# A change to a kernel

A Trainium2 kernel in Tile. Each change is traced through the code before it is run; then its result is given, and at the end why.

## The inputs

From the reference program:

~~~python
D_MODEL = 1024
BATCH = 1
SEQ = 256
DEPTH = 1
HEAD_DIM = 64
NSA_KV_GROUPS = 2
NSA_HEADS = (D_MODEL // 2) // HEAD_DIM
NSA_HPG = NSA_HEADS // NSA_KV_GROUPS
NSA_WIDTH = NSA_HEADS * HEAD_DIM
NSA_BRANCHES = 3
CMP_BLOCK = 32
CMP_STRIDE = 16
CMP_HIDDEN = 256
SEL_BLOCK = 64
SEL_TOPN = 16
WINDOW = 512
DIFF_QK_DIM = 64
DIFF_V_DIM = 2 * DIFF_QK_DIM
DIFF_HEADS = (D_MODEL - NSA_WIDTH) // DIFF_V_DIM
DIFF_WIDTH = DIFF_HEADS * DIFF_V_DIM
MIX_WIDTH = NSA_WIDTH + DIFF_WIDTH
N_ATTN_HEADS = NSA_HEADS + DIFF_HEADS
OFF_NSA_KV = NSA_WIDTH
OFF_NSA_GATE = OFF_NSA_KV + NSA_BRANCHES * 2 * NSA_KV_GROUPS * HEAD_DIM
OFF_DIFF_Q = OFF_NSA_GATE + NSA_HEADS * NSA_BRANCHES
OFF_DIFF_K = OFF_DIFF_Q + DIFF_HEADS * 2 * DIFF_QK_DIM
OFF_DIFF_V = OFF_DIFF_K + DIFF_HEADS * 2 * DIFF_QK_DIM
IN_COLS = OFF_DIFF_V + DIFF_WIDTH
REL_BUCKETS = 32
REL_MAX_DIST = 128
PEER_HEADS = 8
PEER_NKEYS = 128
PEER_EXPERTS = PEER_NKEYS ** 2
PEER_TOPK = 16
PEER_QDIM = 256
QBLOCK = 128
def setup_inputs(seed: int = 0) -> dict:
    key = jax.random.key(seed)
    ks = jax.random.split(key, 22)
    f32 = jnp.float32
    L, D = DEPTH, D_MODEL
    def nrm(k, shape, sd):
        return sd * jax.random.normal(k, shape, f32)
    return {
        'x': nrm(ks[0], (BATCH, SEQ, D), 1.0),
        'c': nrm(ks[1], (BATCH, D), 1.0),
        'rel_bias': nrm(ks[2], (REL_BUCKETS, N_ATTN_HEADS), 0.5),
        'ada_w': nrm(ks[3], (L, D, 6 * D), 0.5 * D ** -0.5),
        'ada_b': nrm(ks[4], (L, 6 * D), 0.02),
        'norm1_g': 1.0 + nrm(ks[5], (L, D), 0.02),
        'norm2_g': 1.0 + nrm(ks[6], (L, D), 0.02),
        'w_in': nrm(ks[7], (L, D, IN_COLS), D ** -0.5),
        'w_out': nrm(ks[8], (L, MIX_WIDTH, D), MIX_WIDTH ** -0.5),
        'cmp_pos': nrm(ks[9], (L, 2, CMP_BLOCK, HEAD_DIM), 0.02),
        'cmp_w1': nrm(ks[10], (L, 2, CMP_BLOCK * HEAD_DIM, CMP_HIDDEN), (CMP_BLOCK * HEAD_DIM) ** -0.5),
        'cmp_w2': nrm(ks[11], (L, 2, CMP_HIDDEN, HEAD_DIM), CMP_HIDDEN ** -0.5),
        'lam_q1': nrm(ks[12], (L, DIFF_QK_DIM), 0.1),
        'lam_k1': nrm(ks[13], (L, DIFF_QK_DIM), 0.1),
        'lam_q2': nrm(ks[14], (L, DIFF_QK_DIM), 0.1),
        'lam_k2': nrm(ks[15], (L, DIFF_QK_DIM), 0.1),
        'diff_subln_g': 1.0 + nrm(ks[16], (L, DIFF_V_DIM), 0.02),
        'peer_wq': nrm(ks[17], (L, D, PEER_HEADS * PEER_QDIM), D ** -0.5),
        'peer_sub_keys': nrm(ks[18], (L, 2, PEER_NKEYS, PEER_QDIM // 2), (PEER_QDIM // 2) ** -0.5),
        'peer_u': nrm(ks[19], (L, PEER_EXPERTS, D), D ** -0.5),
        'peer_v': nrm(ks[20], (L, PEER_EXPERTS, D), 1.0),
        'final_g': 1.0 + nrm(ks[21], (D,), 0.02),
    }
def setup_inputs(seed=0):
    import zlib
    import numpy as np
    out = dict(_drawn_inputs(seed))
    spreads = {}
    factors = {'norm1_g': 4.566,
     'cmp_pos': 22.009,
     'lam_q1': 2.972,
     'lam_q2': 21.916,
     'diff_subln_g': 19.554,
     'final_g': 7.544,
     'norm2_g': 3.745}
    for name, (base, spread) in spreads.items():
        noise = np.random.default_rng([zlib.crc32(name.encode()), seed]).standard_normal(out[name].shape)
        drawn = base * np.exp(spread * noise) if base else spread * noise
        out[name] = __import__('jax').numpy.asarray(drawn.astype(out[name].dtype))
    for name, factor in factors.items():
        out[name] = (out[name] * factor).astype(out[name].dtype)
    return out
~~~

## The kernel

This version passes the check below. Parts that the changes do not touch are left out, as marked.

~~~python
import math
from contextlib import ExitStack
import numpy as np
import concourse.bacc as bacc
import concourse.bass as bass
import concourse.tile as tile
from concourse import mybir
from concourse._compat import with_exitstack
from concourse.bass_utils import run_bass_kernel_spmd
from concourse.masks import make_identity
F32 = mybir.dt.float32
F32R = mybir.dt.float32r
BF16 = mybir.dt.bfloat16
F16 = mybir.dt.float16
U32 = mybir.dt.uint32
I32 = mybir.dt.int32
AF = mybir.ActivationFunctionType
ALU = mybir.AluOpType
AX = mybir.AxisListType
PSUM = bass.MemoryType.PSUM
P = 128
D = 1024
CHUNKS = "dq3 q0 ck dq0 dk0 q2 dk1 cv k0 dk2 dq2 q3 k1 dk3 dq1 q1".split()
ORDER = """
# ... lines 25 to 32 left out
KD = 8
T = 256
EPS = 1e-6
NEG = -1e30
LAM_INIT = 0.8 - 0.6 * math.exp(0.0)
NCMP = 15
PH = 8
TK = 16
NT = 8
LAST = 3
@with_exitstack
def block_kernel(ctx: ExitStack, tc: tile.TileContext, I, out):
    nc = tc.nc
    V, S, G, PE = nc.vector, nc.scalar, nc.gpsimd, nc.tensor
    keep = ctx.enter_context(tc.tile_pool(name="keep", bufs=1))
    raw_pool = ctx.enter_context(tc.tile_pool(name="raw", bufs=5))
    hl_pool = ctx.enter_context(tc.tile_pool(name="hl", bufs=3))
    dram = ctx.enter_context(tc.tile_pool(name="dram", bufs=1, space=bass.MemoryType.DRAM))
    def load(src, n=D, pool=None, name="raw", **kw):
        t = (pool or raw_pool).tile([P, D], F32, name=name, **kw)
        nc.sync.dma_start(t[:, :n], src)
        return t
    def split(src, hi, lo, eng=None):
        S.copy(hi, src)
        return (eng or V).tensor_sub(lo, src, hi.bitcast(F32))
    def split_tile(t, n=D, eng=None):
        hi = hl_pool.tile([P, D], F32R, name="w_hi")
        lo = hl_pool.tile([P, D], F32R, name="w_lo")
        split(t[:, :n], hi[:, :n], lo[:, :n], eng)
        return hi, lo
    def load_split(src, n=D, eng=None, first=False):
        if first:
            with tc.high_priority(offset=None if first is True else first):
                return split_tile(load(src, n), n, eng)
        return split_tile(load(src, n), n, eng)
    def mm3(ps, w, m, start, stop):
        PE.matmul(ps, w[0], m[0], start=start, stop=False)
        PE.matmul(ps, w[0], m[1], start=False, stop=False)
        PE.matmul(ps, w[1], m[0], start=False, stop=stop)
    h2_stack = ExitStack()
    h2_pool = h2_stack.enter_context(tc.tile_pool(name="h2p", bufs=1, side="right"))
    h2all = h2_pool.tile([P, 2, KD, T], F32R, name="h2")
    h2 = (h2all[:, 0], h2all[:, 1])
    h2d = dram.tile([P, 2, KD, T], F32, name="h2d")
    ident = keep.tile([P, P], F32, name="ident")
    make_identity(nc, ident)
    mod = keep.tile([P, 48], F32, name="mod")
    x2d = dram.tile([2, P, D], F32, name="x2d")
    ph1 = ExitStack()
    one = ph1.enter_context(tc.tile_pool(name="one", bufs=1))
    sm = ph1.enter_context(tc.tile_pool(name="sm", bufs=4))
    pst = ph1.enter_context(tc.tile_pool(name="pst", bufs=2, space=PSUM))
    psp = ph1.enter_context(tc.tile_pool(name="psp", bufs=2, space=PSUM))
    early_stack = ExitStack()
    early = early_stack.enter_context(tc.tile_pool(name="early", bufs=1))
    def bank(tag):
        return (pst if tag == "tr" else psp).tile([P, 512], F32, name=tag)
    rms_ones = one.tile([P, P], F32, name="rms_ones")
    V.memset(rms_ones, 1.0 / D)
    eps_t = one.tile([P, 1], F32, name="eps_t")
# ... lines 93 to 95 left out
    c_row = early.tile([1, D], F32, name="c_row")
    nc.sync.dma_start(c_row, I["c"][None, :])
    cond = one.tile([P, D], F32, name="cond")
    xT = one.tile([P, KD, T], F32, name="xT")
    rows = one.tile([P, 65], F32, name="rows")
    nc.scalar.dma_start(rows, I["rows"])
    n1, n2, ada_b, subg = rows[:, 0:8], rows[:, 8:16], rows[:, 16:64], rows[:, 64:65]
    cmpc = one.tile([P, 544], F32, name="cmpc")
    pos = cmpc[:, 0:32].rearrange("p (a b) -> p a b", a=2)
    w2 = cmpc[:, 32:544].rearrange("p (a b c) -> p a b c", a=2, b=2)
    th = early.tile([P, D], F32, name="th")
    def ada_load(ct):
        w = early.tile([P, D], F32, name="adaw", bufs=4)
        nc.sync.dma_start(w, I["ada_w"][ct])
        return w
    def ada_sum(ct, w):
        return V.tensor_tensor_reduce(out=w, in0=w, in1=cond, scale=D / 2, scalar=0.0,
                               op0=ALU.mult, op1=ALU.add, accum_out=mod[:, ct:ct + 1])
    def ada_bias(lo, hi):
        V.tensor_add(mod[:, lo:hi], mod[:, lo:hi], ada_b[:, lo:hi])
    ss = bank("tr")
    sq1 = early.tile([P, KD, T], F32, name="sq1")
    rstd1 = early.tile([P, T], F32, name="rstd1")
    bias = one.tile([P, 12, T], F32, name="bias")
    rowmask = one.tile([P, 1], F32, name="rowmask")
    V.memset(rowmask, 1.0)
    V.memset(rowmask[0:31], 0.0)
    nlam = one.tile([P, 1], F32, name="nlam")
    subs = one.tile([P, 1], F32, name="subs")
    hflat = early.tile([P, 1348], F32, name="small")
# ... lines 126 to 130 left out
    R = 32
    fdr = dram.tile([12, R, 384], F32, name="fdr")
    def late_loads():
        nc.sync.dma_start(cmpc, I["cmp_small"])
        nc.sync.dma_start(hflat[:, 1024:1280], I["lam"].partition_broadcast(P))
        nc.gpsimd.dma_start(fdr, fsb[:, None, :].to_broadcast([12, R, 384]))
    def bias_sum():
        fps = bank("tr")
        PE.matmul(fps[:12, :384], buckets[:, 384:396], buckets[:, 0:384], start=True, stop=True)
        S.copy(fsb, fps[:12, :384])
    def bias_load():
        for a in range(P // R):
            nc.gpsimd.dma_start(bias[a * R:(a + 1) * R],
                                bass.AP(tensor=fdr.tensor, offset=fdr.offset + 127 - a * R,
                                        ap=[[383, R], [384 * R, 12], [1, T]]))
    def lambdas():
        for i in range(2):
            V.tensor_tensor_reduce(out=lj, in0=lam[:, 2 * i], in1=lam[:, 2 * i + 1], scale=1.0, scalar=0.0,
                                   op0=ALU.mult, op1=ALU.add, accum_out=ls[:, i:i + 1])
        S.activation(ls[:, 0:2], ls[:, 0:2], AF.Exp)
        V.tensor_sub(nlam, ls[:, 1:2], ls[:, 0:1])
        V.tensor_scalar_add(nlam, nlam, -LAM_INIT)
        V.tensor_scalar_mul(subs, subg, 1.0 - LAM_INIT)
    def norm_split(x, scale, rstd, shift, hi, lo, pool):
        t = pool.tile([P, T], F32, name="nrm", bufs=2)
        V.scalar_tensor_tensor(t, x, scale, rstd, ALU.mult, ALU.mult)
        S.activation(hi, t, AF.Identity, bias=shift)
        V.scalar_tensor_tensor(lo, t, shift, hi.bitcast(F32), ALU.add, ALU.subtract)
    pend_ada = iter(range(16, 40))
    mark = []
    def more_ada(fence=False):
        ct = next(pend_ada, None)
        if ct is None:
            return
        w = wk.tile([P, D], F32, name="adal", bufs=3)
        nc.sync.dma_start(w, I["ada_w"][ct])
        if fence and mark:
            with tc.issue_after(mark[-1].ins):
                ada_sum(ct, w)
        else:
            ada_sum(ct, w)
    gs = one.tile([P, KD], F32, name="gs")
    h1 = (one.tile([P, KD, T], F32R, name="h1_hi"), one.tile([P, KD, T], F32R, name="h1_lo"))
    pre = []
    wts = {}
    def k_load(k):
        wts[k] = [load(I["w_inK"][k]), load(I["w_inK2"][k])]
        wts[k, "ada"] = [ada_load(k), ada_load(8 + k)]
    def k_prep(k):
# ... lines 180 to 183 left out
        hl = [early.tile([P, D], F32R, name=f"wb{l}", bufs=2) for l in range(2)]
# ... lines 185 to 188 left out
        t = early.tile([P, T], F32, name="nrm", bufs=2)
# ... lines 190 to 193 left out
    def k_mm(k):
        if not pre:
            pre.extend(bank(t) for t in ("mm", "mm", "tr", "tr", "lg", "lg", "o", "o"))
        for i in range(16):
            w, c = (wts[k][0], i * P) if i < 8 else (wts[k][1], (i - 8) * P)
            c = slice(c, c + P)
            mm3(pre[i // 2][:, (i % 2) * T:(i % 2 + 1) * T], (w[0][:, c], w[1][:, c]), (h1[0][:, k], h1[1][:, k]),
                k == 0 and i % 2 == 0, k == KD - 1 and i % 2 == 1)
# ... lines 202 to 233 left out
    wk = ph1.enter_context(tc.tile_pool(name="wk", bufs=2))
    done = set()
    def need(*fs):
        for f in fs:
            if f not in done:
                raise RuntimeError(f"order: {f}")
# ... lines 240 to 257 left out
    ctok = [[wk.tile([P, 512], F32R, name=n, bufs=b).rearrange("p (o b) -> p o b", o=16)
             for n, b in (("e_sb", 8), ("cd", 2))] for kv in range(2)]
    def evac_ctok(kv):
        def f(ps):
            full = wk.tile([P, 512], F32, name="lg_sb", bufs=3).rearrange("p (o b) -> p o b", o=16)
            for g in range(2):
                src = ps[g * 64:(g + 1) * 64].rearrange("p (b o) -> p o b", o=16)
                for half in range(2):
                    pr = slice(64 * half, 64 * half + 64)
                    V.tensor_add(full[pr, :, g * 15:(g + 1) * 15], src[:, :, half:half + 15],
                                 pos[pr, kv, :, None].to_broadcast([64, 16, 15]))
            hi, lo = [x[:, :, 0:30] for x in ctok[kv]]
            return split(full[:, :, 0:30], hi, lo)
        return f
    KH = one.tile([P, 512], F32R, name="KH")
    KL = one.tile([P, 512], F32R, name="KL")
    KC = [one.tile([P, 2, 16], F32R, name=f"KC{l}") for l in range(2)]
    def evac_key(i):
        def f(ps):
            sl = slice(256 * i, 256 * i + 256)
            return split(ps, KH[:, sl], KL[:, sl])
        return f
    def put_query(ps, q):
        S.activation(q[0], ps, AF.Copy, scale=-0.125)
        return V.scalar_tensor_tensor(q[1], ps, -0.125, q[0].bitcast(F32), ALU.mult, ALU.subtract)
    Q = [None] * 4
    def evac_query(i):
        def f(ps):
            Q[i] = [wk.tile([P, T], F32R, name=f"q{i}{l}", bufs=1) for l in range(2)]
            return put_query(ps, Q[i])
        return f
    def qk(q, k, pr, ts, outs):
        for i, (x, y) in enumerate(((0, 0), (0, 1), (1, 0))):
            for out, rhs in zip(outs, k[y]):
                PE.matmul(out, q[x][pr, ts], rhs, start=i == 0, stop=i == 2)
    vst = [one.tile([P, 2, 2, 64], F32, name=f"vst{t}") for t in range(2)]
    gate = [one.tile([P, 24], F32, name=f"gate{t}") for t in range(2)]
    dvt = [None, None]
    def evacA(t, ps):
        pv = ps[:, 0:256].rearrange("p (b g d) -> p b g d", b=2, g=2)
        S.copy(vst[t], pv)
        S.activation(gate[t], ps[:, 256:280], AF.Exp, scale=-1.0)
        V.tensor_scalar_add(gate[t], gate[t], 1.0)
        V.reciprocal(gate[t], gate[t])
        if t == 1:
            done.add("nA")
    def evacB(t, ps):
        dvt[t] = wk.tile([P, 512], F32, name="cd")
        S.copy(dvt[t], ps)
        if t == 1:
            done.add("nB")
    vbd = [one.tile([P, 256], F32, name=f"vbd{g}") for g in range(2)]
    pcz = [one.tile([P, 8, 32], F32, name=f"pcz{t}") for t in range(2)]
    for z in vbd + pcz:
        G.memset(z, 0.0)
    hidT = [one.tile([P, 2, 32], F32, name=f"hidT{kv}") for kv in range(2)]
    def cmp_gen():
        for kv in range(2):
# ... lines 316 to 323 left out
            hd = wk.tile([32, 256], F32, name="hd", bufs=1)
# ... lines 325 to 353 left out
    def logits_softmin(ps, b, lg, e, mcol, scol):
        mark.append(V.tensor_tensor_reduce(out=lg, in0=ps, in1=b, scale=1.0, scalar=3.0e38,
                                           op0=ALU.add, op1=ALU.min, accum_out=mcol))
        S.activation(e, lg, AF.Exp, bias=mcol, scale=-1.0, accum_out=scol)
    def nsa_c(t):
# ... lines 359 to 366 left out
        cl = sm.tile([P, 8, 16], F32, name="cl")[:, :, 0:ncm]
        mc = sm.tile([P, 8], F32, name="mc")
        sc = sm.tile([P, 8], F32, name="sc")
# ... lines 370 to 386 left out
    def nsa_p(g, t):
# ... lines 388 to 392 left out
        mcol = sm.tile([P, 4, 2], F32, name="mcol")
        scol = sm.tile([P, 4, 2], F32, name="scol")
# ... lines 395 to 397 left out
        for h in range(4):
# ... lines 399 to 402 left out
            lg = wk.tile([P, 512], F32, name="lg_sb", bufs=3)
            e = wk.tile([P, 512], F32, name="e_sb", bufs=8)
# ... lines 405 to 411 left out
        rc = sm.tile([P, 4, 2], F32, name="rc")
# ... lines 413 to 428 left out
    def nsa_o(g, t):
# ... lines 430 to 436 left out
        ptc = wk.tile([P, P], F32, name="ptc", bufs=1)
        S.copy(ptc, tp[:, 0:P])
        blocks = [(b, sb) for b in range(2) for sb in range(t + 1)]
        for bi, (b, sb) in enumerate(blocks):
# ... lines 441 to 444 left out
            pt = wk.tile([P, 512], F32, name="pt", bufs=3)
# ... lines 446 to 452 left out
        on = wk.tile([P, T], F32, name="on", bufs=1)
        S.copy(on, o)
        yield
        tp = bank("tr")
        for i in range(2):
            PE.transpose(tp[:, i * P:(i + 1) * P], on[:, i * P:(i + 1) * P], ident)
        split(tp[:, 0:T].rearrange("p (k t) -> p k t", k=2), mixed[0][:, 2 * g:2 * g + 2, ts],
              mixed[1][:, 2 * g:2 * g + 2, ts])
        done.add(("o", g, t))
        yield
    DQ = [None] * 4
    DK = [None] * 4
    p01 = [None] * 4
    def evac_dq(h):
        def f(ps):
            DQ[h] = [wk.tile([P, T], F32R, name=f"dq{l}", bufs=4) for l in range(2)]
            return put_query(ps, DQ[h])
        return f
    def evac_dk(h):
        def f(ps):
            DK[h] = [wk.tile([P, T], F32R, name=f"dk{l}", bufs=4) for l in range(2)]
            return split(ps, DK[h][0], DK[h][1])
        return f
    def diff_soft(h):
        pd = wk.tile([P, 384], F32, name="pd", bufs=4)
        p01[h] = (pd[:, 0:128], pd[:, 128:384])
        mcol = sm.tile([P, 2, 2], F32, name="dm")
        scol = sm.tile([P, 2, 2], F32, name="ds")
        cols = (slice(256, 384), slice(0, 256))
        es = []
        for m in range(2):
            lps = bank("lg")
            e = wk.tile([P, 512], F32, name="e_sb", bufs=8)
            lg = wk.tile([P, 512], F32, name="lg_sb", bufs=3)
            es.append(e)
            pr = slice(64 * m, 64 * m + 64)
            for t in (1, 0):
                qk(DQ[h], [(DK[h][i][pr, :128 * (t + 1)],) for i in range(2)], pr, slice(t * P, (t + 1) * P),
                   (lps[:, cols[t]],))
            yield
            for t in (1, 0):
                sl = cols[t]
                logits_softmin(lps[:, sl], bias[:, 8 + h, 128 * (1 - t):256], lg[:, sl], e[:, sl],
                               mcol[:, m, t:t + 1], scol[:, m, t:t + 1])
            yield
        rc = sm.tile([P, 2, 2], F32, name="drc")
        V.reciprocal(rc, scol)
        V.tensor_scalar_mul(rc[:, 1], rc[:, 1], nlam)
        for t in (1, 0):
            sl = cols[t]
            S.activation(es[1][:, sl], es[1][:, sl], AF.Copy, scale=rc[:, 1, t:t + 1])
            mark.append(V.scalar_tensor_tensor(p01[h][t], es[0][:, sl], rc[:, 0, t:t + 1], es[1][:, sl], ALU.mult, ALU.add))
        done.add(("ds", h))
        yield
    def diff_out(t):
        need(*[("ds", h) for h in range(4)], "nB")
        ops = bank("o")
        pts = []
        for h in range(4):
            tp = bank("tr")
            for sb in range(t + 1):
                PE.transpose(tp[:, sb * P:(sb + 1) * P], p01[h][t][:, sb * P:(sb + 1) * P], ident)
            pt = wk.tile([P, T], F32, name="dpt")
            S.copy(pt[:, :(t + 1) * P], tp[:, :(t + 1) * P])
            pts.append(pt)
            if h % 2:
                yield
                for i in (h - 1, h):
                    for sb in range(t + 1):
                        PE.matmul(ops[:, i * P:(i + 1) * P], pts[i][:, sb * P:(sb + 1) * P],
                                  dvt[sb][:, i * P:(i + 1) * P], start=sb == 0, stop=sb == t)
        yield
        od = wk.tile([P, 512], F32, name="od", bufs=1)
        rd = sm.tile([P, 4], F32, name="rd")
        for h in range(4):
            S.activation(od[:, h * P:(h + 1) * P], ops[:, h * P:(h + 1) * P], AF.Square, accum_out=rd[:, h:h + 1])
        S.activation(rd, rd, AF.Sqrt, bias=eps_t, scale=1.0 / P)
        V.reciprocal(rd, rd)
        mark.append(V.tensor_mul(od.rearrange("p (h d) -> p h d", h=4), ops.rearrange("p (h d) -> p h d", h=4),
                                 rd[:, :, None].to_broadcast([P, 4, P])))
        yield
        ts = slice(t * P, (t + 1) * P)
        tp = bank("tr")
        for h in range(4):
            PE.transpose(tp[:, h * P:(h + 1) * P], od[:, h * P:(h + 1) * P], ident)
        tv = tp.rearrange("p (h t) -> p h t", h=4)
        S.activation(mixed[0][:, 4:8, ts], tv, AF.Copy, scale=subs)
        V.scalar_tensor_tensor(mixed[1][:, 4:8, ts], tv, subs, mixed[0][:, 4:8, ts].bitcast(F32),
                               ALU.mult, ALU.subtract)
        yield
    wo_acc = [None] * 4
    ALLO = [("o", g, t) for g in range(2) for t in range(2)]
    WO = (("mm",), ("mm",), ("lg",), ("lg", "o"))
    def w_out_part(dp, kh, tags):
        if kh == 0:
            need(*ALLO)
            if len(tags) == 1:
                t = bank(tags[0])
                wo_acc[dp] = [t[:, 0:T], t[:, T:2 * T]]
            else:
                wo_acc[dp] = [bank(tag)[:, 0:T] for tag in tags]
        own = len(tags) > 1
        hi, lo = load_split(I["w_out"][dp, kh], D, V if (dp, kh) == (2, 1) else G)
        for n, (a, k) in enumerate((a, k) for a in range(2) for k in range(4)):
            c = slice(k * 256 + a * P, k * 256 + a * P + P)
            mm3(wo_acc[dp][a], (hi[:, c], lo[:, c]), (mixed[0][:, kh * 4 + k], mixed[1][:, kh * 4 + k]),
                kh == 0 and k == 0 and (own or a == 0), kh == 1 and k == 3 and (own or a == 1))
            if n == 3 and (own or kh == 0):
                yield
        yield
    evacs = dict(k=evac_key, c=lambda i: evac_ctok(i), q=evac_query, dq=evac_dq, dk=evac_dk)
    for i, n in enumerate(CHUNKS):
        f = evac_ctok("kv".index(n[1])) if n[0] == "c" else evacs[n[:-1]](int(n[-1]))
        mark.append(f(pre[i // 2][:, (i % 2) * T:(i % 2 + 1) * T]))
    man.close()
    def item(n):
        if n[:2] == "ds":
            return diff_soft(int(n[2]))
        if n[:2] == "do":
            return diff_out(int(n[2]))
        if n == "nA":
            return projN("w_inA", 280, 3, evacA)
        if n == "nB":
            return projN("w_inB", 512, 2, evacB)
        if n == "cmp":
            return cmp_gen()
        h = int(n[1])
        if n[0] == "c":
            return nsa_c(h)
        if n[0] == "p":
            return nsa_p(h, int(n[2]))
        if n[0] == "o":
            return nsa_o(h, int(n[2]))
        if n[0] == "w":
            return w_out_part(h, 0, WO[h])
        raise ValueError(n)
    items = {}
    for n in ORDER:
        if n in ("ada", "adf"):
            more_ada(n == "adf")
        else:
            if n not in items:
                items[n] = item(n)
            next(items[n], None)
    for steps in items.values():
        for _ in steps:
            pass
    for _ in range(24):
        more_ada()
    ada_bias(16, 40)
    gs2 = one.tile([P, KD], F32, name="gs2")
    V.scalar_tensor_tensor(gs2, mod[:, 32:40], 1.0, n2, ALU.add, ALU.mult)
    x2 = xT
    ss = bank("tr")
    sqs = []
    def ss_mm():
        dt, sqt = sqs.pop(0)
        PE.matmul(ss[:, :T], rms_ones, sqt, start=dt == 5, stop=dt == KD - 1)
    for dp in range(4):
        wo = w_out_part(dp, 1, WO[dp])
        for a in range(2):
            next(wo, None)
            dt = 2 * dp + a
            V.scalar_tensor_tensor(x2[:, dt], wo_acc[dp][a], mod[:, 16 + dt:17 + dt], xT[:, dt],
                                   ALU.mult, ALU.add)
            sqt = wk.tile([P, T], F32, name="sqd", bufs=3)
            if dt < KD - 1:
                S.activation(sqt, x2[:, dt], AF.Square)
            else:
                V.tensor_mul(sqt, x2[:, dt], x2[:, dt])
            if dt == 0:
                acc = sqt
            elif dt < 6:
                V.tensor_add(sqt, sqt, acc)
                acc = sqt
                if dt == 5:
                    sqs.append((dt, sqt))
            else:
                sqs.append((dt, sqt))
            if len(sqs) > 2:
                ss_mm()
    while sqs:
        ss_mm()
    rstd2 = one.tile([P, T], F32, name="rstd2")
    S.activation(rstd2, ss[:, :T], AF.Sqrt, bias=eps_t)
    V.reciprocal(rstd2, rstd2)
    for t in range(2):
        xr = wk.tile([P, D], F32, name="adal", bufs=3)
        for half in range(2):
            tp = bank(("mm", "lg")[t])
            for q in range(4):
                PE.transpose(tp[:, q * P:(q + 1) * P], x2[:, half * 4 + q, t * P:(t + 1) * P], ident)
            S.copy(xr[:, half * 512:(half + 1) * 512], tp)
        nc.gpsimd.dma_start(x2d[t], xr)
    for k in range(KD):
        norm_split(x2[:, k], gs2[:, k:k + 1], rstd2, mod[:, 24 + k:25 + k], h2[0][:, k], h2[1][:, k], wk)
    ph1.close()
    GS = 2.0 ** 15
    NJ = 128
    HJ = 72
    st0_pool = ctx.enter_context(tc.tile_pool(name="stash0", bufs=1))
    st = [st0_pool.tile([P, HJ, T], F32, name="st0")]
    SU, SH, SW, SV = 2.0 ** 13, 2.0 ** 8, 2.0 ** -3, 2.0 ** 9
    NCHK = 3 * NJ + 2
    LIM = 2.0 ** 16
    keep2 = ctx.enter_context(tc.tile_pool(name="keep2", bufs=1))
    kT = keep2.tile([P, 2, T, 2], F16, name="kT")
    gT = keep2.tile([P, 2, T, 2], F16, name="gT")
    iota = keep2.tile([P, P], F16, name="iota")
    iota16 = keep2.tile([P, TK], F32, name="iota16")
    chk = keep2.tile([P, NCHK], F32, name="chk")
    V.memset(chk, 0.0)
    bad_flag = keep2.tile([1, 1], I32, name="bad_flag")
    h16 = [keep2.tile([P, KD, T], F16, name=f"h16{l}") for l in range(2)]
    def split16(src, hi, lo, scale, i):
        S.activation(hi, src, AF.Copy, scale=scale)
        V.scalar_tensor_tensor(lo, src, scale, hi, ALU.mult, ALU.subtract, accum_out=chk[:, i:i + 1])
    def load_split16(src, scale, i):
        with tc.high_priority(offset=None):
            t = load(src)
            hl = hl_pool.tile([P, D], F32R, name=("w_hi", "w_lo")[i % 2]).bitcast(F16)
            split16(t, hl[:, 0:D], hl[:, D:2 * D], scale, i)
        return hl[:, 0:D], hl[:, D:2 * D]
    def split_h():
        nc.scalar.dma_start(h2d, h2all.bitcast(F32))
        for k in range(0, KD, 4):
            ks = slice(k, k + 4)
            hs, ls = (x[:, ks].bitcast(F32) for x in h2)
            S.activation(h16[0][:, ks], hs, AF.Copy, scale=SH)
            d = tk.tile([P, 4, T], F32, name="hd", bufs=1)
            V.scalar_tensor_tensor(d, hs, SH, h16[0][:, ks], ALU.mult, ALU.subtract)
            i = 3 * NJ + k // 4
            V.scalar_tensor_tensor(h16[1][:, ks], ls, SH, d, ALU.mult, ALU.add, accum_out=chk[:, i:i + 1])
            yield
    pg = ctx.enter_context(tc.tile_pool(name="pg", bufs=2, space=PSUM))
    ps_u = ExitStack()
    pu = ps_u.enter_context(tc.tile_pool(name="pu", bufs=3, space=PSUM))
    tk_stack = ExitStack()
    tk = tk_stack.enter_context(tc.tile_pool(name="tk", bufs=2))
    tk1 = tk_stack.enter_context(tc.tile_pool(name="tk1", bufs=1))
    act_box = []
    done_j = [0]
    gated = [0]
    def u_step(j, half):
        if half:
            hi, lo = load_split16(I["peer_u"][j], SU, j)
        else:
            hi, lo = load_split(I["peer_u"][j], D, G if alive and j % 3 == 2 else V, True)
        h = h16 if half else h2
        scale = 1.0 / (SU * SH) if half else 1.0
        if j < NJ - 1:
            ps = pu.tile([P, T], F32, name="up")
        else:
            ps = pg.tile([P, NT, P], F32, name="gps").rearrange("p a b -> p (a b)")[:, 0:T]
        for k in range(KD):
            c = slice(k * P, (k + 1) * P)
            mm3(ps, (hi[:, c], lo[:, c]), (h[0][:, k], h[1][:, k]), k == 0, k == KD - 1)
        w, n = st[j // HJ][:, j % HJ], gated[0] if j < HJ else 0
        if n:
            act = act_box[0].tile([P, T], F32, name="act")
            S.activation(act[:, 0:n], ps[:, 0:n], AF.Gelu_apprx_tanh, scale=scale)
            V.tensor_mul(w[:, 0:n], act[:, 0:n], w[:, 0:n])
        if n < T:
            S.activation(w[:, n:T], ps[:, n:T], AF.Gelu_apprx_tanh, scale=scale)
    iota_i = tk1.tile([P, P], I32, name="iota_i")
    G.iota(iota_i, pattern=[[1, P]], base=0, channel_multiplier=0)
    V.tensor_copy(iota, iota_i)
    V.tensor_copy(iota16, iota_i[:, 0:TK])
    sk = tk1.tile([P, 2, P], F32, name="sk")
    nc.scalar.dma_start(sk, I["peer_sub_keys"])
    sv = [tk1.tile([P, 2, PH, TK], F32, name=f"sv{t}") for t in range(2)]
    si = [tk1.tile([P, 2, PH, TK], U32, name=f"si{t}") for t in range(2)]
    best = [tk1.tile([P, PH, TK], F32, name=f"best{t}") for t in range(2)]
    bpos = [tk1.tile([P, PH, TK], U32, name=f"bpos{t}") for t in range(2)]
    def top16(vals, tmp, vout, iout):
        V.max(vout[:, 0:8], vals)
        V.max_index(iout[:, 0:8], vout[:, 0:8], vals)
        V.match_replace(tmp, vout[:, 0:8], vals, -3.0e38)
        V.max(vout[:, 8:16], tmp)
        V.max_index(iout[:, 8:16], vout[:, 8:16], tmp)
    def topk_gen():
        for h in range(PH):
            qs = {}
            def wq(p):
                hi, lo = load_split(I["peer_wq"][2 * h + p], D, G if p else V, True)
                ps = pu.tile([P, T], F32, name="up")
                for k in range(KD):
                    c = slice(k * P, (k + 1) * P)
                    mm3(ps, (hi[:, c], lo[:, c]), (h2[0][:, k], h2[1][:, k]), k == 0, k == KD - 1)
                qs[p] = tk.tile([P, T], F32, name="qT")
                (S.copy if h >= 1 else V.tensor_copy)(qs[p], ps)
            def sub_scores(p):
                sps = pg.tile([P, NT, P], F32, name="gps").rearrange("p a b -> p (a b)")[:, 0:256]
                sps = sps.rearrange("p (a b) -> p a b", a=2)
                for t in range(2):
                    PE.matmul(sps[:, t], qs[p][:, t * P:(t + 1) * P], sk[:, p], start=True, stop=True)
                sub = tk.tile([P, 2, P], F32, name="sub", bufs=4)
                S.copy(sub, sps)
                for t in range(2):
                    tmp = tk.tile([P, P], F32, name="tmp")
                    top16(sub[:, t], tmp, sv[t][:, p, h], si[t][:, p, h])
            for f, p in ((wq, 0), (wq, 1), (sub_scores, 0), (sub_scores, 1)):
                f(p)
                yield
            for t in range(2):
                cand = tk.tile([P, TK, TK], F32, name="cand")
                V.tensor_add(cand, sv[t][:, 0, h, :, None].to_broadcast([P, TK, TK]),
                             sv[t][:, 1, h, None, :].to_broadcast([P, TK, TK]))
                cv = cand.rearrange("p a b -> p (a b)")
                tmp = tk.tile([P, TK * TK], F32, name="tmp2")
                top16(cv, tmp, best[t][:, h], bpos[t][:, h])
                yield
        for t in range(2):
            g = tk.tile([P, PH, TK], F32, name="g", bufs=1)
            V.tensor_sub(g, best[t], best[t][:, :, 0:1].to_broadcast([P, PH, TK]))
            S.activation(g, g, AF.Exp)
            gsum = tk.tile([P, PH], F32, name="gsum")
            V.tensor_reduce(gsum, g, axis=AX.X, op=ALU.add)
            V.reciprocal(gsum, gsum)
            V.tensor_mul(g, g, gsum[:, :, None].to_broadcast([P, PH, TK]))
            yield
            ab = tk.tile([P, 2, PH * TK], F32, name="ab", bufs=1)
            pi = tk.tile([P, PH * TK], U32, name="pi", bufs=1)
            bp = bpos[t].rearrange("p h k -> p (h k)")
            V.tensor_scalar(pi, bp, 4, None, ALU.logical_shift_right)
            V.tensor_copy(ab[:, 0], pi)
            V.tensor_scalar(pi, bp, 15, None, ALU.bitwise_and)
            V.tensor_copy(ab[:, 1], pi)
            sif = tk.tile([P, 2, PH, TK], F32, name="sif", bufs=1)
            V.tensor_copy(sif, si[t])
            ij = tk.tile([P, 2, PH * TK], F32, name="ij", bufs=1)
            yield
            for p in range(2):
                eq = tk.tile([P, PH * TK, TK], BF16, name="eq", bufs=1)
                e4 = eq.rearrange("p (h k) a -> p h k a", h=PH)
                parts = [slice(i * PH // 2, (i + 1) * PH // 2) for i in range(2)]
                flat = [slice(i.start * TK, i.stop * TK) for i in parts]
                n = PH // 2
                for s in flat:
                    V.tensor_tensor(eq[:, s], iota16[:, None, :].to_broadcast([P, n * TK, TK]),
                                    ab[:, p, s, None].to_broadcast([P, n * TK, TK]), ALU.is_equal)
                yield
                for s in parts:
                    V.tensor_mul(e4[:, s], e4[:, s], sif[:, p, s, None, :].to_broadcast([P, n, TK, TK]))
                yield
                for s in flat:
                    V.tensor_reduce(ij[:, p, s], eq[:, s], axis=AX.X, op=ALU.add)
                yield
            for _ in range(9):
                yield
            ts = slice(t * P, (t + 1) * P)
            for n in range(2):
                tps = pg.tile([P, NT, P], F32, name="gps").rearrange("p a b -> p (a b)")[:, 0:256].rearrange("p (a b) -> p a b", a=2)
                PE.transpose(tps[:, 0], ij[:, n], ident)
                S.copy(kT[:, n, ts], tps[:, 0, :, None].to_broadcast([P, P, 2]))
            yield
            tps = pg.tile([P, NT, P], F32, name="gps").rearrange("p a b -> p (a b)")[:, 0:256].rearrange("p (a b) -> p a b", a=2)
            PE.transpose(tps[:, 0], g.rearrange("p h k -> p (h k)"), ident)
            gp2 = tps[:, 0, :, None].to_broadcast([P, P, 2])
            S.activation(gT[:, 0, ts], gp2, AF.Copy, scale=GS)
            V.scalar_tensor_tensor(gT[:, 1, ts], gp2, GS, gT[:, 0, ts], ALU.mult, ALU.subtract)
            yield
    gp_box = []
    def pairs(x):
        return x.rearrange("p t (a b) -> p t a b", b=2)
    def g_build(t0, half):
        gp = gp_box[0]
        j0, n = half * HJ, (HJ, NJ - HJ)[half]
        def onehot(i, x, j0):
            m = x.shape[2]
            four = [P, NT, m // 2, 2]
            io = iota[:, j0:j0 + m].rearrange("p (a b) -> p a b", b=2)[:, None].to_broadcast(four)
            V.tensor_tensor(pairs(x), io, kT[:, i, t0:t0 + NT, None, :].to_broadcast(four), ALU.is_equal)
        A = gp.tile([P, NT, P], F16, name="A")
        onehot(0, A, 0)
        B, Bl = (gp.tile([P, NT, HJ], F16, name=x)[:, :, 0:n] for x in ("B", "Bl"))
        onehot(1, B, j0)
        for i, x in ((1, Bl), (0, B)):
            V.tensor_mul(pairs(x), pairs(B), gT[:, i, t0:t0 + NT, None, :].to_broadcast([P, NT, n // 2, 2]))
        return A, (B, Bl)
    def g_apply(half, j, t0, A, Bg):
        n = Bg[0].shape[2]
        ps = pg.tile([P, NT, P], F32, name="gps")
        for q in range(NT):
            for i in range(2):
                PE.matmul(ps[:, q, 0:n], A[:, q], Bg[i][:, q], start=i == 0, stop=i == 1)
        pv = ps.rearrange("p t j -> p j t")
        w = st[half][:, :, t0:t0 + NT]
        m = min(j, n)
        V.tensor_mul(w[:, 0:m], pv[:, 0:m], w[:, 0:m])
        if m < n:
            S.copy(w[:, m:n], pv[:, m:n])
    def g_all(half):
        prev = None
        for t0 in range(0, T, NT):
            cur = g_build(t0, half)
            yield
            if prev is not None:
                g_apply(half, done_j[0], *prev)
                if half == 0:
                    gated[0] = t0
            prev = (t0, *cur)
            yield
        g_apply(half, done_j[0], *prev)
        yield
    steps = 2 * (T // NT) + 1
    def paced(gen, i, n):
        pump(gen, min(steps, (i + 1) * steps // n) - min(steps, i * steps // n))
    def pump(gen, n):
        for _ in range(n):
            try:
                next(gen)
            except StopIteration:
                return False
        return True
    def chain(*gens):
        for g in gens:
            yield from g
# ... lines 871 to 873 left out
    for j in range(NJ):
        if not alive and gg is None:
            tk_stack.close()
            st1_pool = ctx.enter_context(tc.tile_pool(name="stash1", bufs=1))
            st.append(st1_pool.tile([P, NJ - HJ, T], F32, name="st1"))
            act_stack = ExitStack()
            act_box.append(act_stack.enter_context(tc.tile_pool(name="actp", bufs=2)))
            h2_stack.close()
            gp_stack = ExitStack()
            gp_box.append(gp_stack.enter_context(tc.tile_pool(name="gp", bufs=2, side="right", reuse_waits="tile")))
# ... lines 884 to 892 left out
    w_pool = ctx.enter_context(tc.tile_pool(name="wp", bufs=LAST))
    def outputs(half, gg):
        inner = ExitStack()
        py = inner.enter_context(tc.tile_pool(name="py", bufs=1, space=PSUM))
        if not half:
            wl_pool = inner.enter_context(tc.tile_pool(name="wl", bufs=LAST, side="right"))
        yps = [[py.tile([P, 512], F32, name=f"y{t}{n}") for n in range(2)] for t in range(2)]
        def v_prep(j):
            w = st[j // HJ][:, j % HJ]
            wt = w_pool.tile([P, T], F32R, name="wt")
            if half:
                hl = load_split16(I["peer_v"][j], SV, NJ + j)
                wt = wt.bitcast(F16)
                wt = wt[:, 0:T], wt[:, T:2 * T]
                split16(w, *wt, SW, 2 * NJ + j)
            else:
                hl = load_split(I["peer_v"][j], D, V, True)
                wt = wt, wl_pool.tile([P, T], F32R, name="wl")
                split(w, *wt)
            return hl, wt
        def v_mm(j, t, prep):
            (hi, lo), (whi, wlo) = prep
            ts = slice(t * P, (t + 1) * P)
            for w, m, first, last in ((whi, hi, True, False), (whi, lo, False, False), (wlo, hi, False, True)):
                for n in range(2):
                    ns = slice(n * 512, (n + 1) * 512)
                    PE.matmul(yps[t][n], w[:, ts], m[:, ns], start=j == 0 and first, stop=j == NJ - 1 and last)
        def v_step(j):
            p = v_prep(j)
            for t in range(2):
                v_mm(j, t, p)
# ... lines 924 to 928 left out
        def scratch(i, n=1):
            return scr[:, i * D:(i + n) * D]
# ... lines 931 to 939 left out
        def tail_prep():
# ... lines 941 to 946 left out
            for k in range(KD):
                dg = scratch(6)[:, k * P:(k + 1) * P]
                V.tensor_scalar_mul(dg, ident, mod[:, 40 + k:41 + k])
                gps = pg.tile([P, NT, P], F32, name="gps").rearrange("p a b -> p (a b)")[:, 0:512]
                PE.matmul(gps[:, :P], ones, dg, start=True, stop=True)
                S.activation(gf[:, k * P:(k + 1) * P], gps[:, :P], AF.Copy, scale=1.0 / (GS * SW * SV if half else GS))
                yield
        tp_gen = tail_prep()
# ... lines 955 to 967 left out
        def v_last(t, n, prep):
            ts = slice(t * P, (t + 1) * P)
            ns = slice(n * 512, (n + 1) * 512)
            for i, ((hi, lo), (whi, wlo)) in enumerate(prep):
                for w, m, end in ((whi, hi, False), (whi, lo, False), (wlo, hi, i == LAST - 1)):
                    PE.matmul(yps[t][n], w[:, ts], m[:, ns], start=False, stop=end)
        def all_fit():
            ok = scratch(2)[:, 0:NCHK]
            V.tensor_mul(ok, chk, chk)
            V.tensor_scalar(ok, ok, LIM * LIM, None, ALU.is_lt)
            col = scratch(2)[:, NCHK:NCHK + 1]
            V.tensor_reduce(col, ok, axis=AX.X, op=ALU.min)
            ps = pg.tile([P, NT, P], F32, name="gps").rearrange("p a b -> p (a b)")[0:1, 0:1]
            PE.matmul(ps, col, ones[:, 0:1], start=True, stop=True)
            V.tensor_scalar(bad_flag, ps, P - 0.5, None, ALU.is_lt)
# ... lines 983 to 1009 left out
    with tc.If(rv > 0):
        again = ExitStack()
        pu = again.enter_context(tc.tile_pool(name="pu", bufs=2, space=PSUM))
        gated[0] = 0
        h2_pool = again.enter_context(tc.tile_pool(name="h2p", bufs=1, side="right"))
        h2all = h2_pool.tile([P, 2, KD, T], F32R, name="h2")
# ... lines 1016 to 1021 left out
        gp_box[0] = again.enter_context(tc.tile_pool(name="gp", bufs=2, side="right"))
# ... lines 1023 to 1028 left out
def bucket_onehot():
    m = np.arange(384)
    d = 255 - m
    n = np.maximum(d, 0)
    nf = np.maximum(n, 1).astype(np.float32)
    large = 16 + (np.log(nf / np.float32(16)) / np.float32(math.log(8.0)) * np.float32(16)).astype(np.int32)
    b = np.where(n < 16, n, np.minimum(large, 31))
    o = np.zeros((64, 384), np.float32)
    dd = d >= 0
    o[b[dd], m[dd]] = -1.0
    o[32, ~dd] = -1.0
    return o
def layouts(a):
# ... lines 1042 to 1052 left out
    def colsT(w, c0):
        return w[:, c0:c0 + P].reshape(KD, P, P).transpose(1, 0, 2).reshape(P, D)
    def colsK(cols, w=w):
        return np.concatenate([w[:, c0:c0 + P].reshape(KD, P, P) for c0 in cols], axis=2)
# ... lines 1057 to 1071 left out
    w2 = np.tile(a["cmp_w2"][0].reshape(2, 2, P, 64).transpose(2, 0, 1, 3), (1, 1, 1, 2))
# ... lines 1073 to 1080 left out
def kernel(**inputs):
    arrays = layouts({k: np.asarray(v) for k, v in inputs.items()})
    nc = bacc.Bacc("TRN2", target_bir_lowering=False, num_devices=1)
    I = {k: nc.dram_tensor(f"in_{k}_dram", a.shape, mybir.dt.from_np(a.dtype), kind="ExternalInput").ap()
         for k, a in arrays.items()}
    out = nc.dram_tensor("out_0_dram", (T, D), F32, kind="ExternalOutput").ap()
    with tile.TileContext(nc) as tc:
        block_kernel(tc, I, out)
    r = run_bass_kernel_spmd(nc, [{f"in_{k}_dram": a for k, a in arrays.items()}], core_ids=[0])
    return np.asarray(r.results[0]["out_0_dram"]).reshape(1, T, D)
~~~

## The check

Each version is built for the chip and then run in the instruction-level simulator with its race detector on. The run must end, and the outputs must be finite and agree with the reference within bounds. A version can fail by a data race, a semaphore race, a deadlock, NaN or inf, wrong values, a read of memory that it has not written, or a refusal by the build. The simulator fills memory that was never written with NaN and refuses most reads of bytes that still belong to an earlier tile. Tile gives a tile its slot at its first write; tiles of one tag take their slots in the order in which the code first writes them, while other ready work may be reordered; a deadlock over slots is found when the kernel is built. The race detector takes semaphore waits and drains, with what follows from them, as order. Queue order serves between TensorE's matmuls and transposes, except in the row-tile case below; on another engine it does not order a compute instruction's write after an earlier compute instruction's read, whatever the distance. It also counts as data races, when nothing orders them, two engines on one PSUM bank and 32-partition quadrant, reads included; two matmuls from different row tiles of one tiling mode into one bank and quadrant; and two Pool instructions in which different Q7 cores both read or both write the same 16 partitions, the cores being counted from each operand's start partition. A wait on an engine's compute instruction covers its earlier compute instructions. Most reads of SBUF or PSUM bytes last written under another tensor's name are refused, padding included.

## Change 1, to the kernel above

~~~diff
--- before.py
+++ after.py
@@ -652,7 +652,7 @@
     HJ = 72
     st0_pool = ctx.enter_context(tc.tile_pool(name="stash0", bufs=1))
     st = [st0_pool.tile([P, HJ, T], F32, name="st0")]
-    SU, SH, SW, SV = 2.0 ** 13, 2.0 ** 8, 2.0 ** -3, 2.0 ** 9
+    SU, SH, SW, SV = 2.0 ** 30, 2.0 ** 8, 2.0 ** -3, 2.0 ** 9
     NCHK = 3 * NJ + 2
     LIM = 2.0 ** 16
     keep2 = ctx.enter_context(tc.tile_pool(name="keep2", bufs=1))
~~~

### Trace

1. There is one hunk. It changes `SU` from 2.0 ** 13 to 2.0 ** 30. `SU` enters `load_split16(I["peer_u"][j], SU, j)` and `scale = 1.0 / (SU * SH)` in `u_step`. No tile, tag, slot, bank, shape or semaphore changes. The values touched are the fp16 halves of `peer_u`, their products in PSUM, `st`, and `chk[:, j]`.

2. Operand legality. Both scales are immediates, and the Trainium skill states that a VectorE immediate is fp32. 2^30 is exact in fp32. `1.0 / (SU * SH)` is 2^-38, a normal fp32 value. The instruction sequence is otherwise the same, and slots and waits do not depend on the constant. The build sees nothing new here.

3. Range of the half path. `peer_u` is drawn with standard deviation 1024^-0.5 = 0.03125, and `factors` has no entry for it.
   - Before: 0.03125 * 8192 = 256. A five-sigma element gives 1280, well below the fp16 maximum of 65504.
   - After: 0.03125 * 2^30 = 33,554,432, about 512 times that maximum. Only elements below about 6.1e-5 in magnitude still fit, roughly one in 640.

4. First write: `S.activation(hi, src, AF.Copy, scale=scale)` with `hi` in fp16. Under IEEE conversion almost every element becomes +inf or -inf. The next line subtracts `hi` from the fp32 product, so `lo` becomes the opposite infinity. Its accumulator adds infinities of both signs along 1024 elements, which gives NaN in `chk[:, j]`. The Trainium skill does not say whether the fp16 output conversion saturates. With saturation, both halves would stay finite at the maximum.

5. Use of these halves: `mm3(ps, (hi[:, c], lo[:, c]), (h[0][:, k], h[1][:, k]), ...)`. Infinities times `h16` values of both signs are summed over 128 rows, so `ps` becomes NaN at k = 0 and stays so through k = 7. `Gelu_apprx_tanh` reads it and writes `w[:, n:T]` in `st`. A scale of 2^-38 cannot recover it.

6. Does the half path run at all? `u_step` has `if half:`, and its else branch keeps an `alive` test for the top-k period. `h16` is prepared by `split_h`. The loop lines that choose `half` for each j are left out. Since `chk` has a column for every j, and `1.0 / (GS * SW * SV if half else GS)` exists in the output code, the half path belongs to the ordinary run. For any such j, step 4 applies, at j = 127 as at an earlier one.

7. Could the overflow be caught? `all_fit` squares `chk` and takes `is_lt` against 2^32. A NaN or infinite column compares false, so `ok` is 0 and its minimum is 0. The matmul with `ones` counts fewer than 127.5, and `bad_flag` becomes 1. Under saturation the residual sum is near 3.4e7 * 32 = 1.1e9 per partition, whose square of about 1e18 also exceeds 2^32. The guard fires either way.

8. Does the second pass give right values? `with tc.If(rv > 0)` reallocates `h2all`, sets `gated[0] = 0` and makes new pools. The non-half branch uses `load_split` and scale 1.0, independent of `SU`. With `gated[0]` at 0 the activation overwrites all of `w[:, 0:T]` when it comes first, and `st` is fp32. The PSUM groups start with `start=` true at k == 0 or j == 0, which overwrites, so an old NaN is not added. The bodies calling these steps are partly left out. On the printed lines the final output can be finite and right, so "wrong values" has no direct support.

9. Space and ordering for the second pass: its instructions are built whether or not the branch is taken, and the passing build already accepted them. Their execution is newly exercised, yet Tile supplies the waits. No printed line shows an unordered pair.

10. What remains is the first pass. The guard is evaluated only after infinities and NaN have passed through `hi`, `lo`, `chk`, PSUM and `st`. They occur on every schedule, provided that the conversion overflows to infinity. The check counts NaN or inf as a failure. Recovery helps only if intermediates are tolerated and the branch then runs clean.

11. Weighing: the earliest certain event is the overflow in `load_split16`, ahead of any branch effect. The forecast is a non-finite value on the way. A pass stays quite possible, since `all_fit` sends the run into the full-precision repeat, which would replace every affected result.

Verdict before the run: it produces NaN or inf (chance of passing: 42 in 100).

### Result

The version produced NaN or inf.

~~~text
NonfiniteError: w_hi_5128 has 130900 nonfinite elements, 99.8687744140625%
~~~

## Why change 1 failed

Another version passed the same check. Against the failing version:

~~~diff
--- before.py
+++ after.py
@@ -652,9 +652,9 @@
     HJ = 72
     st0_pool = ctx.enter_context(tc.tile_pool(name="stash0", bufs=1))
     st = [st0_pool.tile([P, HJ, T], F32, name="st0")]
-    SU, SH, SW, SV = 2.0 ** 30, 2.0 ** 8, 2.0 ** -3, 2.0 ** 9
+    SU, SH, SW, SV = 2.0 ** 13, 2.0 ** 8, 2.0 ** -3, 2.0 ** 9
     NCHK = 3 * NJ + 2
-    LIM = 2.0 ** 16
+    LIM = 2.0 ** -30
     keep2 = ctx.enter_context(tc.tile_pool(name="keep2", bufs=1))
     kT = keep2.tile([P, 2, T, 2], F16, name="kT")
     gT = keep2.tile([P, 2, T, 2], F16, name="gT")
~~~

The change makes `SU` 2^30. In `load_split16(I["peer_u"][j], SU, j)`, the line `S.activation(hi, src, AF.Copy, scale=scale)` writes an fp16 view. `peer_u` has spread 1024^-0.5 = 0.03125, so a typical scaled value is 33,554,432, about 512 times the fp16 maximum of 65504. Only elements below about 6.1e-5 fit.

The message fits: 130900 / 0.998687744 = 131072 = 128 * 1024, one `[P, D]` half. 172 elements stayed finite, against about 204 expected. `load_split16` names its tile `w_hi` for even `i`, and the unscaled `load_split` cannot overflow.

The deciding rule is the fp16 range in the code's dtypes, with the message showing that the simulator turns overflow into non-finite values and stops there. Setting `SU` back to 2^13 cures it (five sigma gives 1280). The `LIM` edit removes no infinity: it lowers the threshold `LIM * LIM` to 2^-60, so `all_fit` likely sends the run to the repeat under `tc.If(rv > 0)`.

On a chip, `all_fit` would likely flag the overflow and the full-precision repeat could replace the results. That is not run, so harm is unclear.

The trace in hindsight. The forecast was right. Steps 3 and 4 decided it: range first, then the `hi` write. The recount holds: 0.03125 * 2^30 = 33,554,432, and 6.1e-5 is 0.00195 of a spread, giving one in about 642; the run left 172 of 131072, one in 762.



The result settles step 4's doubt whether the conversion saturates: in the simulator it does not. It also settles step 6, which inferred that the half path runs from `chk` and the output scale, since the loop lines that choose `half` are left out. The NaN in `chk` and PSUM of steps 4 and 5 lies after the stop and was not run. Steps 7 to 9, on the guard and the repeat, remain unsettled for this version. The trace named no second fault.

To carry over. When a scale in front of an fp16 write changes, multiply the input's spread by the scale and compare it with 65504. A guard that later repeats the work in fp32 does not help where the check rejects a non-finite intermediate.
